# A change to a kernel

A Trainium2 kernel in Tile for eight cores. Each change is traced through the code before it is run; then its result is given, and at the end why.

## The inputs

From the reference program:

~~~python
D_MODEL = 1024
BATCH = 1
SEQ = 256
DEPTH = 2
GRID_W = 64
CTX_LEN = 256
EPS = 1e-6
ROPE_THETA = 10000.0
Q_BLOCK = 128
N_MOD = 6
CHUNK = 128
A_GROUPS = 4
A_WIDTH = 512
A_HEAD = A_WIDTH // A_GROUPS
B_WIDTH = 512
POOL_WINDOWS = (2, 4, 8, 16)
B_GROUP = B_WIDTH // len(POOL_WINDOWS)
AB_IN = 2 * A_WIDTH + B_WIDTH
AB_OUT = A_WIDTH + B_WIDTH
HEAD_DIM = 64
C_HEADS = 8
C_KV_HEADS = 2
C_Q = C_HEADS * HEAD_DIM
C_KV = C_KV_HEADS * HEAD_DIM
D_HEADS = 8
D_NOPE = 64
D_ROPE = 32
D_V = 64
Q_RANK = 384
KV_RANK = 256
OFF_KC = C_Q
OFF_VC = OFF_KC + C_KV
OFF_CQ = OFF_VC + C_KV
OFF_CKV = OFF_CQ + Q_RANK
OFF_KR = OFF_CKV + KV_RANK
CD_IN = OFF_KR + D_ROPE
CD_OUT = C_HEADS * HEAD_DIM + D_HEADS * D_V
D_FF = 2816
N_EXPERTS = 8
TOP_K = 2
D_FF_EXPERT = 2816
kernel_name = "hybrid_diffusion_prefix_trunk"
_drawn_inputs = setup_float32
def setup_float32(seed: int = 0) -> dict:
    key = jax.random.key(0)
    ks = iter(jax.random.split(key, 32))
    n_even = (DEPTH + 1) // 2
    n_odd = DEPTH // 2
    D = D_MODEL
    def nrm(shape, scale):
        return scale * jax.random.normal(next(ks), shape, jnp.float32)
    def gain(shape):
        return 1.0 + 0.1 * jax.random.normal(next(ks), shape, jnp.float32)
    return {
        "x": nrm((BATCH, SEQ, D), 1.0),
        "c": nrm((BATCH, D), 1.0),
        "ctx": nrm((BATCH, CTX_LEN, D), 1.0),
        "c_ctx": nrm((D,), 1.0),
        "ada_w": nrm((DEPTH, D, N_MOD * D), D ** -0.5),
        "ada_b": nrm((DEPTH, N_MOD * D), 0.02),
        "ab_w_in": nrm((n_even, D, AB_IN), D ** -0.5),
        "a_v_gain": gain((n_even, A_WIDTH)),
        "a_w_s": nrm((n_even, A_GROUPS, CHUNK, CHUNK), CHUNK ** -0.5),
        "a_b_s": gain((n_even, A_GROUPS, CHUNK)),
        "b_w_pool": nrm((n_even, len(POOL_WINDOWS), B_GROUP, B_GROUP), B_GROUP ** -0.5),
        "b_scale": gain((n_even, B_WIDTH)),
        "ab_w_out": nrm((n_even, AB_OUT, D), AB_OUT ** -0.5),
        "ffn_w_gate": nrm((n_even, D, D_FF), D ** -0.5),
        "ffn_w_up": nrm((n_even, D, D_FF), D ** -0.5),
        "ffn_w_down": nrm((n_even, D_FF, D), D_FF ** -0.5),
        "cd_w_in": nrm((n_odd, D, CD_IN), D ** -0.5),
        "c_q_gain": gain((n_odd, HEAD_DIM)),
        "c_k_gain": gain((n_odd, HEAD_DIM)),
        "d_cq_gain": gain((n_odd, Q_RANK)),
        "d_ckv_gain": gain((n_odd, KV_RANK)),
        "d_w_uq": nrm((n_odd, Q_RANK, D_HEADS * (D_NOPE + D_ROPE)), Q_RANK ** -0.5),
        "d_w_ukv": nrm((n_odd, KV_RANK, D_HEADS * (D_NOPE + D_V)), KV_RANK ** -0.5),
        "cd_w_out": nrm((n_odd, CD_OUT, D), CD_OUT ** -0.5),
        "moe_router": nrm((n_odd, D, N_EXPERTS), D ** -0.5),
        "moe_w_gate": nrm((n_odd, N_EXPERTS, D, D_FF_EXPERT), D ** -0.5),
        "moe_w_up": nrm((n_odd, N_EXPERTS, D, D_FF_EXPERT), D ** -0.5),
        "moe_w_down": nrm((n_odd, N_EXPERTS, D_FF_EXPERT, D), D_FF_EXPERT ** -0.5),
        "final_gain": gain((D,)),
    }
def setup_float32(seed=0):
    import zlib
    import numpy as np
    out = dict(_drawn_inputs(seed))
    spreads = {}
    factors = {'c_q_gain': 8.0, 'c_k_gain': 7.016, 'd_cq_gain': 3.794}
    for name, (base, spread) in spreads.items():
        noise = np.random.default_rng([zlib.crc32(name.encode()), seed]).standard_normal(out[name].shape)
        drawn = base * np.exp(spread * noise) if base else spread * noise
        out[name] = __import__('jax').numpy.asarray(drawn.astype(out[name].dtype))
    for name, factor in factors.items():
        out[name] = (out[name] * factor).astype(out[name].dtype)
    return out
def setup_inputs():
    return {k: jnp.asarray(v).astype(jnp.bfloat16) for k, v in setup_float32(0).items()}
~~~

## The kernel

This version passes the check below. Parts that the changes do not touch are left out, as marked.

~~~python
import numpy as np
import concourse.bass as bass
from concourse import mybir
BF = mybir.dt.bfloat16
F32 = mybir.dt.float32
H = mybir.dt.float16
I32 = mybir.dt.int32
ACT = mybir.ActivationFunctionType
OP = mybir.AluOpType
AX = mybir.AxisListType
G = [list(range(8))]
A8 = ("core_a", "core_b", "hbm")
EPS = 1e-6
NE = 8
FS = 352
MT = [(0, 128), (128, 128), (256, 96)]
MX = [0, 128, 224]
def input_shard_spec():
    return {
        "ada_w": (None, None, A8),
        "ada_b": (None, A8),
        "a_w_s": (None, None, ("core_b", "hbm"), None),
# ... lines 23 to 27 left out
        "moe_w_up": (None, None, None, A8),
        "moe_w_down": (None, None, A8, None),
    }
def _pool_table():
    t = np.zeros((8, 96, 4, 64), np.float32)
    for r in range(8):
        s = min(max(32 * r - 8, 0), 208)
        for g, w in enumerate((2, 4, 8, 16)):
            for i in range(32):
# ... lines 37 to 42 left out
                for v in range(2):
                    t[r, 48 * v + pos - s, g, 32 * v + i] -= 1.0
    return t
def _rope(rot):
    ax = rot // 2
    t = np.arange(256)
    inv = 10000.0 ** (-np.arange(0, ax, 2, dtype=np.float32) / ax)
    ang = np.concatenate([(t // 64)[:, None] * inv, (t % 64)[:, None] * inv], -1).astype(np.float32)
    return np.cos(ang), np.sin(ang)
def _rope_table():
    out = np.zeros((8, 64, 192), np.float32)
    cc, sc = _rope(64)
    cd, sd = _rope(32)
    for r in range(8):
        sl = slice(32 * r, 32 * r + 32)
        out[r, :32, 0:64] = np.concatenate([cc[sl], cc[sl]], 1)
        out[r, :32, 64:128] = np.concatenate([-sc[sl], sc[sl]], 1)
# ... lines 60 to 62 left out
        out[r, 32:, 128:160] = 1.0
    return out
def kernel(tc, ins, outs):
    nc = tc.nc
    V, S, T, P = nc.vector, nc.scalar, nc.tensor, nc.gpsimd
# ... lines 68 to 72 left out
    def sbpool(name, **kw):
        p = tc.sbuf_pool(name=name, bufs=1, **kw)
        es.append(p)
        return p.__enter__()
    wp = sbpool("wts")
    pers = sbpool("pers")
    cur = [pers]
    def phase(name):
        if cur[0] is not pers:
            es.pop().__exit__(None, None, None)
        cur[0] = sbpool(name, reuse_waits="tile") if name else pers
    psp = tc.psum_pool(name="ps", bufs=8)
    pp = psp.__enter__()
    def bank(dt=F32):
        return pp.tile([128, 512 if dt == F32 else 1024], dt, name="bank", tag="bank")
    PERS = set("cm zero iota1 iotaf eps dum xc s16a s16b vrow rtb gqk rtr ident triu onesD ones1 ct cth sil silf vec mine0 mine1 mt0 mt1 mods0 mods1 "
               "sc1_0 sc2_0 sc1_1 sc2_1 xT tmp sq hN rb h2 h1 rtf hb hm lg top nv0 ex".split())
    nrs = [0]
    def table(f, src=None):
        return S.activation(dum[:], eps[0:1, 0:1] if src is None else src, f, bias=eps[0:1, 0:1], scale=0.0)
    def rsq(dst, src, after=None):
        nrs[0] += 1
        t = at(list(dst.shape), F32, f"rsq{nrs[0]}")
        i = S.activation(t[:], src, ACT.Sqrt, bias=eps[0:dst.shape[0], 0:1])
        if after is not None:
            tc.add_manual_dep(i.ins, after.ins.name, NOSYNC, reason="table order")
        V.reciprocal(dst, t[:])
    def wt(shape, off, name, dt=BF):
        return wp.tile(shape, dt, name=name, tag=name, offset=off)
    def at(shape, dt, name, **kw):
        return (pers if name in PERS else cur[0]).tile(shape, dt, name=name, tag=name, **kw)
# ... lines 104 to 111 left out
    NOSYNC = mybir.DependencyInfo(mybir.DependencyClass.NoSync, mybir.DependencyReason.DATA)
    SYNC = mybir.DependencyInfo(mybir.DependencyClass.Sync, mybir.DependencyReason.DATA)
    gate = [None]
    depth = [2]
    def ldw(out, in_):
        i = ld(out=out, in_=in_)
        if gate[0] is not None:
            tc.add_manual_dep(i.ins, gate[0].ins.name, SYNC, reason="bulk load behind the exchange")
        if len(bulk) >= depth[0]:
            tc.add_manual_dep(i.ins, bulk[-depth[0]].ins.name, SYNC, reason="bulk load depth")
        bulk.append(i)
    def lds(out, in_):
        i = ld(out=out, in_=in_)
        tc.add_manual_dep(i.ins, bulk[-1].ins.name, NOSYNC, reason="small load behind the bulk load")
    xd, cd_ = ins["x"], ins["ctx"]
    vrow = at([96, 128], BF, "vrow")
    def lds2(out, in_):
        lds(out, in_)
    la = nc.scalar.dma_start
    GU = 11328
    DN = 6144
    w_ada0 = wt([128, 8, 768], 40960, "w_ada0")
    w_in = [wt([128, 8, 512], 8192 * i, f"w_in{i}") for i in range(3)]
    w_out = wt([128, 8, 1024], 24576, "w_out")
    w_fg = wt([128, 8, FS], 5 * GU, "w_fg")
    w_fu = wt([128, 8, FS], 5 * GU + 5632, "w_fu")
    w_fd = wt([128, 3, 1024], 6 * GU, "w_fd")
    w_ada1 = wt([128, 8, 768], 6 * GU + DN, "w_ada1")
# ... lines 140 to 143 left out
    def kp(src):
        return src.rearrange("(k p) n -> p k n", p=128)
    ada = ins["ada_w"]
    cm = at([128, 256], H, "cm")
# ... lines 148 to 150 left out
    def rows(p):
        return nc.s_assert_within(32 * p - 8 + 8 * ((7 - p) // 7) - 8 * (p // 7), 0, 208), nc.s_assert_within(128 * (p // 4), 0, 128)
    def own(p):
        return nc.s_assert_within(8 - 8 * ((7 - p) // 7) + 8 * (p // 7), 0, 16)
    def vload(a, b, src, q=nc.sync.dma_start):
        q(out=vrow[a:b, :], in_=src.rearrange("(k p) -> k p", p=128))
# ... lines 157 to 161 left out
    ld(out=cm[:], in_=c_mat[:])
    ldw(out=w_ada0[:, 0:4, :], in_=kp(ada[0, 0:512, :]))
    gpid = nc.gpsimd.partition_id()
    chunks = ((ld, pid, xd, tx), (nc.gpsimd.dma_start, gpid, cd_, tcx))
    for q, p, src, tt in chunks:
        q(out=tt[:], in_=src[0, bass.ds(rows(p)[1], 128), :])
    ldw(out=w_ada0[:, 4:8, :], in_=kp(ada[0, 512:1024, :]))
    for v, (q, p, src, tt) in enumerate(chunks):
        q(out=th[48 * v:48 * v + 48, :], in_=src[0, bass.ds(rows(p)[0], 48), :])
    win = ins["ab_w_in"]
    def ld_in(i):
        for h in range(2):
            ldw(out=w_in[i][:, 4 * h:4 * h + 4, :], in_=kp(win[0, 512 * h:512 * h + 512, 512 * i:512 * i + 512]))
    w_gu = [wt([128, 16 * FS], e * GU, f"w_gu{e}") for e in range(NE)]
    w_dn = [wt([128, 3, 1024], 8 * GU + e * DN, f"w_dn{e}") for e in range(NE)]
    def ld_down(dst, src):
        ldw(out=dst[:, 0:2, :], in_=src[0:256, :].rearrange("(m p) n -> p m n", p=128))
        ldw(out=dst[0:96, 2, :], in_=src[256:352, :])
    def ld_gu(es_, parts=(0, 1)):
        for e in es_:
            for a in parts:
                nm = ("moe_w_gate", "moe_w_up")[a]
                ldw(out=w_gu[e][:, 8 * FS * a:8 * FS * a + 8 * FS].rearrange("p (k n) -> p k n", k=8), in_=kp(ins[nm][0, e]))
    ld_in(1)
    idh = cm[:, 0:128]
# ... lines 187 to 219 left out
    def warm(n, after, bk_=None):
        ps = bank() if bk_ is None else bk_
        for i in range(n):
            m_ = T.matmul(ps[:], zero[:], iotaf[:], start=True, stop=True)
            tc.add_manual_dep(m_.ins, after.ins.name, SYNC, reason="clock keep-alive")
    mis = []
    def ada_mods(l, w):
# ... lines 227 to 236 left out
        mi = V.tensor_add(m[:], pv[:, :, 0:2], t[:])
        mis.append(mi)
        every = at([128, 8, 12], F32, f"mods{l}")
        gather(every[:], m[:].rearrange("p i v -> p (i v)"), "R p f -> S p R f", src=mi)
        M = every[:].rearrange("p r (i v) -> p (r i) v", v=2)
# ... lines 242 to 244 left out
        V.tensor_scalar_add(sc2[:], M[:, 32:40, :], 1.0)
        return dict(sh1=M[:, 0:8, :], sc1=sc1, g1=M[:, 16:24, :], sh2=M[:, 24:32, :], sc2=sc2, g2=M[:, 40:48, :])
    def xchg(out, in_, src=None, **kw):
        with tc.collective(replica_groups=G, shared_outs=[out], sems=1) as cc:
            (recv,) = cc.sems
            inc = cc.remote_dma_broadcast_einops(out, in_, remote_sem=recv, **kw)
            gate[0] = src or cc.last_trigger
            cc.wait_inc(recv, inc, acquire=[out])
    def xchg2(outs_, ins_, src=None, **kw):
        with tc.collective(replica_groups=G, shared_outs=[o[:] for o in outs_], sems=2) as cc:
            incs = [cc.remote_dma_broadcast_einops(o[:], i, remote_sem=r, **kw) for o, i, r in zip(outs_, ins_, cc.sems)]
            gate[0] = src or cc.last_trigger
            for o, r, n in zip(outs_, cc.sems, incs):
                cc.wait_inc(r, n, acquire=[o[:]])
    def gather(out, in_, pat, src=None, **kw):
        xchg(out, in_, src, repeat=pat, **kw)
    def a2a(out, in_, src=None, pat="R p S f -> S p R f"):
        xchg(out, in_, src, rearrange=pat)
# ... lines 263 to 266 left out
    def msq(i):
        t, n = tiles[i]
        return S.activation(junk[0:n, :], t[0:n, :], ACT.Square, scale=1.0 / 32, accum_out=ms[0:n, i:i + 1])
    msq(0)
    msq(1)
# ... lines 272 to 280 left out
    pt = at([96, 4, 64], H, "pt")
    lds(pt[:], c_pool[bass.ds(pid, 1), :, :, :].rearrange("a p g t -> (a p) g t"))
    bsb = at([128, 4, 32], BF, "bsb")
    lds(bsb[:], ins["a_b_s"][0:1].flatten().partition_broadcast(128).rearrange("a (g p) -> a g p", g=4))
# ... lines 285 to 287 left out
    for h in range(2):
        ldw(out=w_out[:, 4 * h:4 * h + 4, :], in_=kp(wo[0, 512 * h:512 * h + 512, :]))
    ldw(out=w_fg[:], in_=kp(ins["ffn_w_gate"][0]))
    ldw(out=w_fu[:], in_=kp(ins["ffn_w_up"][0]))
    ld_down(w_fd, ins["ffn_w_down"][0])
    V.tensor_copy(triu[:], cm[:, 128:256])
    hCH = [at([128, 8, 128], H, "hC0"), at([128, 8, 128], H, "hC1"), at([128, 8, 96], H, "hH")]
    def token_t(i):
# ... lines 296 to 298 left out
        tc.add_manual_dep(ti.ins, mis[0].ins.name, NOSYNC, reason="modulation vectors first")
# ... lines 300 to 303 left out
        if i:
            S.copy(out=hCH[i][:], in_=pv[:, :, 0:n])
        else:
            V.tensor_copy(hCH[i][:], pv[:, :, 0:n])
    token_t(0)
# ... lines 309 to 318 left out
    V.tensor_copy(xT[:].rearrange("p k (v t) -> p k v t", v=2),
                  pv[:, :, 0:96].rearrange("p k (v t) -> p k v t", v=2)[:, :, :, bass.ds(own(nc.vector.partition_id()), 32)])
    hH = hCH[2][:].rearrange("p k (v t) -> p k v t", v=2)
    def mod1(ap, k, v, eng):
        sc, sh = m0["sc1"][:, k, v:v + 1], m0["sh1"][:, k, v:v + 1]
        if eng == 2:
            P.tensor_scalar(ap, ap, sc, sh, OP.mult, OP.add)
        elif eng:
            S.activation(ap, ap, ACT.Identity, bias=sh, scale=sc)
        else:
            V.tensor_scalar(ap, ap, sc, sh, OP.mult, OP.add)
    for v in range(2):
# ... lines 331 to 346 left out
    for g in range(4):
        for k in range(8):
            T.matmul(pu[:, g, :], w_in[0][:, k, 128 * g:128 * g + 128], hH[:, k, :, bass.ds(oT_, 32)], start=(k == 0), stop=(k == 7), skip_group_check=True)
    ug = at([128, 4, 64], F32, "ug")
    ugi = S.activation(ug[:], pu, ACT.Gelu)
# ... lines 352 to 364 left out
    zb = at([96, 512], H, "zb")
    S.copy(out=zb[:], in_=psz[0:96, :])
    cat = at([128, 8, 64], H, "cat")
    psp_ = bank()
# ... lines 369 to 371 left out
    pool_t = at([128, 4, 64], H, "pool_t")
    S.copy(out=pool_t[:], in_=ppv)
    wsv = at([128, 2, 4, 32], H, "wsv")
    for v in range(2):
# ... lines 376 to 391 left out
    def vb(a):
        return a.unsqueeze(3).to_broadcast([128, 8, 2, 32])
    def v4(a):
        return a.rearrange("p k (v t) -> p k v t", v=2)
    last = [None]
    sq = at([128, 8, 64], BF, "sq")
# ... lines 398 to 400 left out
    def resid(pss_, g, n=64, sc=None, st=None, np_=4, out=None, sh=None, wm=(0, 0)):
        st = bank() if st is None else st
        w = 8 // np_
        def bc(a, q):
            if n == 64:
                return a[:, q, :].unsqueeze(3).to_broadcast([128, q.stop - q.start, 2, 32])
            return a[:, q, 0:1].to_broadcast([128, q.stop - q.start, 32])
        def v4(a, q):
            return a[:, q, 0:n].rearrange("p k (v t) -> p k v t", v=2) if n == 64 else a[:, q, 0:n]
        for h in range(0, 8, w):
            q = slice(h, h + w)
            pv = pss_[h // 4][:, 0:4 * n].rearrange("p (k t) -> p k t", k=4)
            z = slice(h % 4, h % 4 + w)
            V.tensor_mul(v4(tmp, q), v4(pv, z), bc(g, q))
            last[0] = V.tensor_add(xT[:, q, 0:n], xT[:, q, 0:n], tmp[:, q, 0:n])
            si = S.activation(sq[:, q, 0:n], xT[:, q, 0:n], ACT.Square)
            for k in range(h, h + w):
                T.matmul(st[:, 0:n], onesD[:], sq[:, k, 0:n], start=(k == 0), stop=(k == 7))
            if wm[h // 4] and h % 4 == 4 - w:
                warm(wm[h // 4], si)
        V.tensor_mul(v4(xc, slice(0, 8)), v4(xT, slice(0, 8)), bc(sc, slice(0, 8)))
        rsq(rb[:, 0:n], st[:, 0:n])
        for h in (0, 4):
            q = slice(h, h + 4)
            last[0] = V.tensor_mul(hN[:, q, 0:n], xc[:, q, 0:n], rb[:, 0:n].unsqueeze(1).to_broadcast([128, 4, n]))
            if sh is not None:
                last[0] = V.tensor_add(v4(hN if out is None else out, q), v4(hN, q), bc(sh, q))
    pm2 = [bank(), bank()]
    for b_ in pm2:
# ... lines 430 to 435 left out
    resid(pm2, m0["g1"], 64, m0["sc2"], out=h2, sh=m0["sh2"], wm=(0, 9))
    table(ACT.Silu, rb[0:1, 0:1])
    warm(4, last[0])
    phase("ph_ffn")
    H2 = [at([128, 8, 256], H, f"H2{h}") for h in range(2)]
    xchg2(H2, [h2[:, 4 * h:4 * h + 4, :].rearrange("p k t -> p (k t)") for h in range(2)], src=last[0], repeat="R p f -> S p R f")
    ldw(out=w_ada1[:], in_=kp(ada[1]))
    for h in range(2):
        ldw(out=w_cd[:, 4 * h:4 * h + 4, :], in_=kp(ins["cd_w_in"][0, 512 * h:512 * h + 512, :]))
    ldw(out=w_uq[:], in_=kp(ins["d_w_uq"][0]))
    ldw(out=w_ukv[:], in_=kp(ins["d_w_ukv"][0]))
    vload(64, 72, ins["final_gain"][:], lds2)
    vload(72, 75, ins["d_cq_gain"][0, :], lds2)
    vload(75, 77, ins["d_ckv_gain"][0, :], lds2)
    rtb = at([64, 192], F32, "rtb")
    lds(rtb[:], c_rope[bass.ds(pid, 1), :, :].rearrange("a p t -> (a p) t"))
    gqk = at([64, 4, 64], BF, "gqk")
    for i, nm in enumerate(("c_q_gain", "c_k_gain")):
# ... lines 454 to 462 left out
    for m, (o, n) in enumerate(MT):
        pg, pu_ = bank(), bank()
        for w, ps in ((w_fg, pg), (w_fu, pu_)):
            for k in range(8):
                T.matmul(ps[0:n, :], w[:, k, o:o + n], H2v[k // 4][:, :, k % 4, :], start=(k == 0), stop=(k == 7))
        S.activation(sg[0:n, :], pg[0:n, :], ACT.Silu)
        V.tensor_mul(fact[0:n, m, :], sg[0:n, :], pu_[0:n, :])
    table(ACT.Sqrt, fact[0:1, 2, 0:1])
# ... lines 471 to 474 left out
    for hf in range(2):
        for j in range(4 * hf, 4 * hf + 4):
# ... lines 477 to 480 left out
            if j % 2:
                pi = S.copy(out=part[hf][:, :, j % 4, :], in_=src)
            else:
                V.tensor_copy(part[hf][:, :, j % 4, :], src)
    xchg2(fr, [p[:].rearrange("p s j t -> p s (j t)") for p in part], src=pi, rearrange="R p S f -> S p R f")
    co = ins["cd_w_out"][0]
    ldw(out=w_co[0:64, :, :], in_=co[0:512, :].rearrange("(r p) n -> p r n", p=64))
    ldw(out=w_co[64:128, :, :], in_=co[512:1024, :].rearrange("(r p) n -> p r n", p=64))
    ld_gu(range(0, 2))
    for hf in range(2):
        ps = bank()
        for r in range(8):
            T.matmul(ps[:, 0:256], idh, fr[hf][:, r, :], start=(r == 0), stop=(r == 7))
        psf.append(ps)
        if hf == 0:
            warm(3, pi)
# ... lines 497 to 509 left out
    tc.add_manual_dep(ci.ins, last[0].ins.name, NOSYNC, reason="late load")
    zp = []
    for a, b in ((1152, 1440), (768, 1152), (512, 768), (0, 512)):
        ps = bank()
        for k in range(8 if a else 4):
            T.matmul(ps[0:64, 0:b - a], h1[:, k, :], w_cd[:, k, a:b], start=(k == 0), stop=(k == 7))
        zp.append(ps)
    zA, zB, zC, zD = [z[0:64, :] for z in zp]
    pk = at([64, 8, 448], H, "pk")
# ... lines 519 to 527 left out
    S.activation(cn[:, 384:640], zA[:, 0:256], ACT.Copy, scale=st1[:, 11:12])
    S.copy(out=krs[:], in_=zA[:, 256:288])
    zn = at([64, 10, 64], H, "zn")
    sqr = at([64, 10, 64], H, "sqr")
    qi = [None]
    def qk_norm(z, a, b):
        qi[0] = S.activation(sqz[:, a:b, :], z, ACT.Square, scale=0.125)
        V.tensor_reduce(st1[:, a:b], sqz[:, a:b], AX.X, OP.add)
        rsq(st1[:, a:b], st1[:, a:b])
        V.tensor_mul(zn[:, a:b], z, st1[:, a:b].unsqueeze(2).to_broadcast([64, b - a, 64]))
        V.tensor_mul(sqr[:, a:b, 0:32], zn[:, a:b, 32:64], tabs[:, 1, a:b, 0:32])
        V.tensor_mul(sqr[:, a:b, 32:64], zn[:, a:b, 0:32], tabs[:, 1, a:b, 32:64])
        V.tensor_mul(zn[:, a:b], zn[:, a:b], tabs[:, 0, a:b])
# ... lines 541 to 552 left out
    for a in range(2):
        ps = bank()
        for k in range(3):
            T.matmul(ps[0:64, 0:384], cnT[:, k, :], w_uq[:, k, 384 * a:384 * a + 384], start=(k == 0), stop=(k == 2))
        qd.append(ps[0:64, 0:384].rearrange("p (h d) -> p h d", d=96))
    kvp = []
    for a in range(2):
        ps = bank()
        for k in range(2):
            T.matmul(ps[0:64, :], cnT[:, 3 + k, :], w_ukv[:, k, 512 * a:512 * a + 512], start=(k == 0), stop=(k == 1))
        kvp.append(ps[0:64, :].rearrange("p (h d) -> p h d", h=4))
    krr = at([64, 2, 32], F32, "krr")
    P.tensor_mul(krr[:, 0, 0:16], krs[:, 16:32], rtb[:, 160:176])
# ... lines 566 to 569 left out
    ai = V.tensor_add(pk[:, :, 0:64], zn[:, 0:8], sqr[:, 0:8])
    ci = S.copy(out=pk[:, :, 128:192].rearrange("p (a b) d -> p a b d", a=2),
           in_=zC[:, 128:256].rearrange("p (a d) -> p a d", a=2).unsqueeze(2).to_broadcast([64, 2, 4, 64]))
    tc.add_manual_dep(ci.ins, qi[0].ins.name, NOSYNC, reason="norms first")
    qr = at([64, 8, 2, 32], F32, "qr")
    qs = at([64, 8, 32], F32, "qs")
    def rt(a, b):
        return rtb[:, a:b].unsqueeze(1).to_broadcast([64, 8, b - a])
    for a in range(2):
        q4 = slice(4 * a, 4 * a + 4)
        S.copy(out=qs[:, q4], in_=qd[a][:, :, 64:96])
        S.copy(out=pk[:, q4, 192:256], in_=qd[a][:, :, 0:64])
    P.tensor_mul(qr[:, :, 0, 0:16], qs[:, :, 16:32], rt(160, 176))
    P.tensor_mul(qr[:, :, 0, 16:32], qs[:, :, 0:16], rt(176, 192))
    P.tensor_mul(qr[:, :, 1, :], qs[:], rt(128, 160))
    ri_ = V.tensor_add(pk[:, :, 256:288], qr[:, :, 0, :], qr[:, :, 1, :])
    tc.add_manual_dep(ri_.ins, ai.ins.name, NOSYNC, reason="last on the path")
    for a in range(2):
        q4 = slice(4 * a, 4 * a + 4)
        S.copy(out=pk[:, q4, 384:448], in_=kvp[a][:, :, 64:128])
        pi = S.copy(out=pk[:, q4, 288:352], in_=kvp[a][:, :, 0:64])
    rk = at([64, 8, 448], H, "rk")
    ti = table(ACT.Exp, pk[0:1, 7, 288:289])
    a2a(rk[:], pk[:], src=ri_)
    warm(8, pi)
    ld_gu([2, 3])
    ld_gu([4], [0])
    v2 = at([128, 4, 128], H, "v2")
    for i, vo in enumerate((128, 384)):
        for b in range(2):
            P.tensor_copy(v2[64 * b:64 * b + 64, :, 64 * i:64 * i + 64], rk[:].rearrange("p (c b) f -> p c b f", b=2)[:, :, b, vo:vo + 64])
    pq = bank(H)
    for r in range(8):
        T.transpose(pq[:, 64 * r:64 * r + 64], rk[:, r, 0:128], idh[0:64, 0:64])
    qT = [at([64, 256], H, "qT0"), at([96, 256], H, "qT1")]
    kT = [at([64, 512], H, "kT0"), at([96, 512], H, "kT1")]
    V.tensor_copy(qT[0][:].rearrange("p (r t) -> p r t", r=8), pq[0:64, 0:512].rearrange("p (r t) -> p r t", r=8)[:, :, 0:32])
    S.copy(out=kT[0][:], in_=pq[64:128, 0:512])
    pq, pk_ = bank(H), bank(H)
    for r in range(8):
        T.transpose(pq[0:96, 32 * r:32 * r + 32], rk[0:32, r, 192:288], idh[0:32, 0:32])
    for r in range(8):
        T.transpose(pk_[0:96, 64 * r:64 * r + 64], rk[:, r, 288:384], idh[0:64, 0:64])
    V.tensor_copy(qT[1][:], pq[0:96, 0:256])
    S.copy(out=kT[1][:], in_=pk_[0:96, 0:512])
    oT = at([128, 8, 32], H, "oT")
    mx = at([128, 4], F32, "mx")
    sm = at([128, 4], F32, "sm")
    pr = [at([128, 512], H, f"pr{c}") for c in range(4)]
    prT = [at([128, 4, 128], H, f"prT{c}") for c in range(4)]
    scs = []
    prev = [None]
    def score(c):
        i, b = c // 2, c % 2
        sc = (64, 96)[i] ** -0.5
        ps = bank()
        T.matmul(ps[:], qT[i][:, 128 * b:128 * b + 128], kT[i][:], start=True, stop=True)
        scs.append(ps)
        r_ = V.tensor_reduce(mx[:, c:c + 1], ps[:], AX.X, OP.max)
        if prev[0] is not None:
            tc.add_manual_dep(r_.ins, prev[0].ins.name, NOSYNC, reason="softmax order")
        m_ = prev[0] = V.tensor_scalar_mul(mx[:, c:c + 1], mx[:, c:c + 1], -sc)
        e_ = S.activation(pr[c][:], ps[:], ACT.Exp, bias=mx[:, c:c + 1], scale=sc, accum_out=sm[:, c:c + 1])
        return e_, m_
    e0, m1_ = score(0)
    e1, _ = score(1)
    score(2)
    score(3)
    pso = bank()
    for c in range(4):
        i, b = c // 2, c % 2
        V.reciprocal(sm[:, c:c + 1], sm[:, c:c + 1])
        V.tensor_scalar_mul(pr[c][:], pr[c][:], sm[:, c:c + 1])
        pt_ = bank(H)
        for r in range(4):
            T.transpose(pt_[:, 128 * r:128 * r + 128], pr[c][:, 128 * r:128 * r + 128], idh)
        if b:
            S.copy(out=prT[c][:].rearrange("p r q -> p (r q)"), in_=pt_[:, 0:512])
        else:
            V.tensor_copy(prT[c][:].rearrange("p r q -> p (r q)"), pt_[:, 0:512])
        for r in range(4):
            T.matmul(pso[64 * i:64 * i + 64, 128 * b:128 * b + 128], v2[:, r, 64 * i:64 * i + 64], prT[c][:, r, :], start=(r == 0), stop=(r == 3), skip_group_check=True)
        if b:
            oi = V.tensor_copy(oT[64 * i:64 * i + 64].rearrange("p r t -> p (r t)"), pso[64 * i:64 * i + 64, 0:256])
    ro = at([128, 8, 32], H, "ro")
    table(ACT.Sqrt, prT[3][0:1, 0, 0:1])
    a2a(ro[:], oT[:], src=oi)
    ld_gu([4], [1])
    ld_gu([5])
    pm2 = [bank(), bank()]
    for j in range(8):
        for r in range(8):
            T.matmul(pm2[j // 4][:, 32 * (j % 4):32 * (j % 4) + 32], w_co[:, r, 128 * j:128 * j + 128], ro[:, r, :], start=(r == 0), stop=(r == 7), skip_group_check=True)
    resid(pm2, m1["g1"], 32, m1["sc2"], sh=m1["sh2"])
    table(ACT.Exp, rb[0:1, 0:1])
    psl = bank()
    for k in range(8):
        T.matmul(psl[0:32, 0:8], hN[:, k, 0:32], rtf[:, k, :], start=(k == 0), stop=(k == 7))
    hb = at([128, 8, 32], H, "hb")
    S.copy(out=hb[:], in_=hN[:, :, 0:32])
    pst = bank(H)
    for k in range(8):
        T.transpose(pst[0:32, 128 * k:128 * k + 128], hb[:, k, :], idh)
    hm = at([32, 1032], H, "hm")
    S.copy(out=hm[:, 0:512], in_=pst[0:32, 0:512])
    S.copy(out=hm[:, 512:1024], in_=pst[0:32, 512:1024])
    lg = at([32, 8], F32, "lg")
    V.tensor_copy(lg[:], psl[0:32, 0:8])
    top = at([32, 8], F32, "top")
    V.max(top[:], lg[:])
    nv0 = at([32, 2], F32, "nv0")
    V.tensor_scalar_mul(nv0[:, 0:1], top[:, 0:1], -1.0)
    ex = at([32, 8], F32, "ex")
    S.activation(ex[:], lg[:], ACT.Exp, bias=nv0[:, 0:1])
    V.scalar_tensor_tensor(lg[:], lg[:], top[:, 1:2], ex[:], OP.is_ge, OP.mult)
    V.tensor_reduce(nv0[:, 1:2], lg[:], AX.X, OP.add)
    V.reciprocal(nv0[:, 1:2], nv0[:, 1:2])
    hi = V.tensor_scalar_mul(hm[:, 1024:1032], lg[:], nv0[:, 1:2])
    table(ACT.Silu, hm[0:1, 1024:1025])
    phase("ph_moe")
    hall = at([128, 2, 1032], H, "hall")
    gather(hall[:], hm[:], "R (p b) f -> S (R p) b f", sizes={"b": 2}, src=hi)
    depth[0] = 4
    def ld_dn(e):
        src = ins["moe_w_down"][0, e]
        ldw(out=w_dn[e][:, 0:2, :], in_=src[0:256, :].rearrange("(m p) n -> p m n", p=128))
        ldw(out=w_dn[e][:, 2, :], in_=src[224:352, :])
    for e in range(2):
        ld_dn(e)
    ld_gu([6])
    for e in range(2, 4):
        ld_dn(e)
    ld_gu([7])
    for e in range(4, 8):
        ld_dn(e)
    psp.__exit__(None, None, None)
    with tc.psum_pool(name="mps", bufs=1) as mp:
        pp = [mp.tile([128, 4, 256], F32, name=f"pp{i}", tag=f"pp{i}") for i in range(3)]
        gb = [mp.tile([128, 512], F32, name=f"gb{i}", tag=f"gb{i}") for i in range(2)]
        two = [p[:].rearrange("p a n -> p (a n)")[:, 512 * h:512 * h + 512] for p in pp for h in range(2)]
        bk = two[0:4] + [g[:] for g in gb] + two[4:6]
        ET = mybir.EngineType
        ri = at([1, 24], I32, "ri")
        sizes = (1, 256, 4, 2, 1024)
        for z, v in enumerate(sizes):
            V.memset(ri[0:1, 16 + z:17 + z], v)
        why = "the counts are clamped to 1..256 and the starts to 256..768 just before the load"
        def vals(eng, a, b, lo, hi):
            return nc.values_load_multi_w_load_instructions(ri[0:1, a:b], engines=[eng], min_val=lo, max_val=hi,
                                                            skip_runtime_bounds_check_because=why)[1]
        const = {}
        for nm, et in (("pe", ET.PE), ("act", ET.Activation), ("dve", ET.DVE)):
            z = 1 if nm == "pe" else 5
            const[nm] = dict(zip(sizes, vals(et, 16, 16 + z, 1, 1024)))
        sgm = [at([128, 256], F32, f"sgm{i}") for i in range(2)]
        for i in range(2):
            P.memset(sgm[i][:], 0.0)
        for i in (4, 5):
            T.matmul(bk[i], zero[:], iotaf[:], start=True, stop=True)
        mk = at([128, 2, 8], BF, "mk")
        V.tensor_scalar(mk[:], hall[:, :, 1024:1032], 0.0, None, OP.is_gt)
        rkp = bk[0][:, 0:24].rearrange("p (a e) -> p a e", a=3)
        T.matmul(rkp[:, 2, :], ones1[:], mk[:, 0, :], start=True, stop=False, skip_group_check=True)
        T.matmul(rkp[:, 2, :], ones1[:], mk[:, 1, :], start=False, stop=True, skip_group_check=True)
        T.matmul(rkp[:, 0, :], triu[:], mk[:, 0, :], start=True, stop=True, skip_group_check=True)
        T.matmul(rkp[:, 1, :], ones1[:], mk[:, 0, :], start=True, stop=False, skip_group_check=True)
        T.matmul(rkp[:, 1, :], triu[:], mk[:, 1, :], start=False, stop=True, skip_group_check=True)
        V.tensor_scalar(ri[:, 0:8], rkp[0:1, 2, :], 1.0, 256.0, OP.max, OP.min)
        r1 = at([128, 2, 8], F32, "r1")
        V.scalar_tensor_tensor(r1[:], rkp[:, 0:2, :], 1.0, mk[:], OP.add, OP.mult)
        cnt = at([128, 8], F32, "cnt")
        cnti = V.tensor_copy(cnt[:], rkp[:, 2, :])
        smt = at([128, 4, 256], H, "smt")
        yc = [at([128, 4, 1024], H, f"yc{i}") for i in range(2)]
        sub = tc.sbuf_pool(name="sub1", bufs=1, reuse_waits="tile")
        cur[0] = sub.__enter__()
        pe_t = [at([128, 2, 256], BF, f"pe{e}") for e in range(4)]
        mul = [None]
        yc0 = [None]
        def onehot(e):
            for b in range(2):
                i = V.tensor_scalar(pe_t[e % 4][:, b, :], iota1[:], r1[:, b, e:e + 1], None, OP.is_equal)
                if mul[0] is not None:
                    tc.add_manual_dep(i.ins, mul[0].ins.name, NOSYNC, reason="after the product")
        onehot(0)
        gt = at([128, 2, 8], F32, "gt")
        mkf = at([128, 2, 8], F32, "mkf")
        cum = at([128, 9], F32, "cum")
        V.memset(cum[:, 0:1], 0.0)
        one8 = at([128, 8], F32, "one8")
        V.memset(one8[:], 1.0)
        V.tensor_tensor_scan(cum[:, 1:9], one8[:], cnt[:], 0.0, OP.mult, OP.add)
        V.tensor_scalar(ri[:, 8:16], cum[0:1, 0:8], 512.0, 256.0, OP.min, OP.add)
        onehot(1)
        regs = {}
        cnts = {}
        def shapes(nm, en, base, pats):
            eng, c = {"pe": T, "act": S, "dve": V}[en], const[en]
            full = [[(c.get(a, a) if isinstance(a, int) else a, c.get(b, b) if isinstance(b, int) else b) for a, b in p + [(1, 1)] * (4 - len(p))]
                    for p in pats]
            for q in range(0, 8, 4):
                eng.move_shape([eng.shape_register(base + q + z) for z in range(4)], full[q:q + 4])
            regs[nm] = [eng.shape_register(base + q) for q in range(8)]
        for nm, et in (("pe", ET.PE), ("act", ET.Activation), ("dve", ET.DVE)):
            cnts[nm] = vals(et, 0, 8, 1, 256)
        shapes("pe", "pe", 0, [[(1, v)] for v in cnts["pe"]])
        shapes("act", "act", 0, [[(1, v), (256, 4)] for v in cnts["act"]])
        shapes("act1", "act", 8, [[(1, v)] for v in cnts["act"]])
        def later_shapes():
            for nm, et, base in (("dve", ET.DVE, 0), ("act", ET.Activation, 16)):
                offs = vals(et, 8, 16, 256, 768)
                shapes(nm + "_in", nm, base, [[(1, v), (256, 4), (0, 2)] for v in cnts[nm]])
                shapes(nm + "_out", nm, base + 8, [[(1, v), (1024, 4), (o, 2)] for v, o in zip(cnts[nm], offs)])
        hg = [at([128, 8, 256], BF, f"hg{i}") for i in range(2)]
        fa = [at([128, 3, 256], BF, f"fa{i}") for i in range(3)]
        def gather_mm(e, g, pb=None):
            pb = pp[0] if pb is None else pb
            for a in range(4):
                k = 4 * g + a
                for b in range(2):
                    T.matmul(pb[:, a, :].shape_from_register(regs["pe"][e]), hall[:, b, 128 * k:128 * k + 128],
                             pe_t[e % 4][:, b, :].shape_from_register(regs["pe"][e]), start=(b == 0), stop=(b == 1), skip_group_check=True)
            dst = hg[e % 2][:, 4 * g:4 * g + 4, :]
            S.activation(dst.shape_from_register(regs["act"][e]), pb[:].shape_from_register(regs["act"][e]), ACT.Copy)
        ng = [0]
        def gu_mm(e, m):
            o = MX[m]
            pb = gb[ng[0] % 2][:].rearrange("p (a n) -> p a n", a=2)
            ng[0] += 1
            for a in range(2):
                for k in range(8):
                    T.matmul(pb[:, a, :].shape_from_register(regs["pe"][e]), w_gu[e][:, (8 * a + k) * FS + o:(8 * a + k) * FS + o + 128],
                             hg[e % 2][:, k, :].shape_from_register(regs["pe"][e]), start=(k == 0), stop=(k == 7), skip_group_check=True)
            s_ = sgm[m % 2]
            S.activation(s_[:].shape_from_register(regs["act1"][e]), pb[:, 0, :].shape_from_register(regs["act1"][e]), ACT.Silu)
            mul[0] = V.tensor_mul(fa[e % 3][:, m, :], s_[:], pb[:, 1, :])
            if m == 1 and yc0[0] is not None:
                tc.add_manual_dep(mul[0].ins, yc0[0].ins.name, NOSYNC, reason="bank first")
            if m == 2:
                V.memset(fa[e % 3][0:32, 2, :], 0.0)
        def spread(pb):
            return pb[:].unsqueeze(1).to_broadcast([128, 4, 4, 256])
        def down_mm(e, g, pb=None):
            pb = pp[1 + g] if pb is None else pb
            for a in range(4):
                j = 4 * g + a
                for m in range(3):
                    T.matmul(pb[:, a, :].shape_from_register(regs["pe"][e]), w_dn[e][:, m, 128 * j:128 * j + 128],
                             fa[e % 3][:, m, :].shape_from_register(regs["pe"][e]), start=(m == 0), stop=(m == 2), skip_group_check=True)
            if g:
                S.activation(yc[g][:].shape_from_register(regs["act_out"][e]), spread(pb).shape_from_register(regs["act_in"][e]), ACT.Copy)
            else:
                yc0[0] = V.tensor_scalar(yc[g][:].shape_from_register(regs["dve_out"][e]), spread(pb).shape_from_register(regs["dve_in"][e]), 1.0, None,
                                         OP.mult)
        cp = at([128, 2, 8], F32, "cp")
        chi = at([128, 2, 4], F32, "chi")
        scm = at([128, 2, 512], H, "scm")
        scl = at([128, 512], H, "scl")
        gather_mm(0, 0)
        gather_mm(0, 1, pp[1])
        later_shapes()
        P.tensor_copy(gt[:], hall[:, :, 1024:1032])
        P.tensor_copy(mkf[:], mk[:])
        P.tensor_tensor(cp[:], r1[:], cum[:, 0:8].unsqueeze(1).to_broadcast([128, 2, 8]), OP.add)
        P.tensor_mul(cp[:], cp[:], mkf[:])
        def scatter_matrix(e):
            def after(i):
                tc.add_manual_dep(i.ins, mul[0].ins.name, NOSYNC, reason="after the product")
            if e == 1:
                after(V.tensor_reduce(chi[:, :, 0:1], cp[:], AX.X, OP.max))
                after(V.tensor_reduce(chi[:, :, 1:2], cp[:], AX.X, OP.add))
                after(V.tensor_reduce(chi[:, :, 3:4], gt[:], AX.X, OP.add))
                P.tensor_sub(chi[:, :, 1:2], chi[:, :, 1:2], chi[:, :, 0:1])
                after(V.tensor_tensor(cp[:], cp[:], chi[:, :, 0:1].to_broadcast([128, 2, 8]), OP.is_equal))
                P.tensor_mul(cp[:], cp[:], gt[:])
            if e == 2:
                after(V.tensor_reduce(chi[:, :, 2:3], cp[:], AX.X, OP.add))
                P.tensor_sub(chi[:, :, 3:4], chi[:, :, 3:4], chi[:, :, 2:3])
            b = (e - 2) % 2
            if e in (2, 3):
                P.tensor_scalar(scm[:, b, :], iotaf[:], chi[:, b, 0:1], chi[:, b, 2:3], OP.is_equal, OP.mult)
            if e in (4, 5):
                P.tensor_scalar(scl[:], iotaf[:], chi[:, b, 1:2], chi[:, b, 3:4], OP.is_equal, OP.mult)
                P.tensor_add(scm[:, b, :], scm[:, b, :], scl[:])
        for e in range(NE):
            more = e + 1 < NE
            gu_mm(e, 2)
            if e + 2 < NE:
                onehot(e + 2)
            if e == NE - 1:
                b7 = bk[0].bitcast(H).rearrange("p (s t) -> p s t", s=4)
                for s in range(4):
                    for b in range(2):
                        T.transpose(b7[:, s, 128 * b:128 * b + 128], scm[:, b, 128 * s:128 * s + 128], idh)
                S.copy(out=smt[:, 0:2], in_=b7[:, 0:2])
                V.tensor_copy(smt[:, 2:4], b7[:, 2:4])
            if e >= 1:
                scatter_matrix(e)
            if more:
                gather_mm(e + 1, 0)
            gu_mm(e, 0)
            if e:
                down_mm(e - 1, 0)
            if more:
                gather_mm(e + 1, 1)
            gu_mm(e, 1)
            if e:
                down_mm(e - 1, 1)
        ys = [wt([128, 4, 512], 2 * GU + 4096 * h, f"ys{h}", H) for h in range(2)]
        part2 = [wt([128, 8, 4, 32], 2 * GU + 8192 + 2048 * h, f"part2{h}", H) for h in range(2)]
        yr = [wt([128, 8, 128], 4 * GU + 2048 * h, f"yr{h}", H) for h in range(2)]
        def slots(hf, s, bi):
            pb = bk[bi].bitcast(H)[:, 512 * (s % 2):512 * (s % 2) + 512]
            for j in range(4):
                T.transpose(pb[:, 128 * j:128 * j + 128], yc[hf][:, j, 256 + 128 * s:256 + 128 * s + 128], idh)
            if s % 2:
                S.copy(out=ys[hf][:, s, :], in_=pb)
            else:
                V.tensor_copy(ys[hf][:, s, :], pb)
        def scat(hf, j):
            return bk[((4, 5), (3, 1))[hf][j // 2]][:, 256 * (j % 2):256 * (j % 2) + 256]
        def scatter(hf):
            for j in range(4):
                for s in range(4):
                    T.matmul(scat(hf, j), ys[hf][:, s, 128 * j:128 * j + 128], smt[:, s, :], start=(s == 0), stop=(s == 3), skip_group_check=True)
        def pack(hf):
            for j in range(4):
                src = scat(hf, j).rearrange("p (b s t) -> p s t b", b=2, s=8)
                dst = part2[hf][:, :, j, :].rearrange("p s (t b) -> p s t b", b=2)
                if j % 2:
                    S.copy(out=dst, in_=src)
                else:
                    i = V.tensor_copy(dst, src)
            return i
        for hf, bi in enumerate((3, 1)):
            slots(hf, 0, bi)
            slots(hf, 1, bi)
        down_mm(NE - 1, 0, pp[2])
        down_mm(NE - 1, 1, pp[1])
        for hf, bi in enumerate((6, 0)):
            slots(hf, 2, bi)
            slots(hf, 3, bi)
            scatter(hf)
            pi = pack(hf)
        xchg2(yr, [p[:].rearrange("p s j t -> p s (j t)") for p in part2], rearrange="R p S f -> S p R f")
        warm(4, pi, bk[7])
        for hf in range(2):
            for r in range(8):
                T.matmul(bk[(2, 6)[hf]][:, 0:128], idh, yr[hf][:, r, :], start=(r == 0), stop=(r == 7))
        table(ACT.Sqrt, part2[1][0:1, 0, 3, 0:1])
# ... lines 920 to 922 left out
        for hf in range(2):
            pb = bk[3 + hf]
            S.copy(out=hb[:, 4 * hf:4 * hf + 4, :], in_=hN[:, 4 * hf:4 * hf + 4, 0:32])
            pb = pb.bitcast(H)
            for k in range(4):
                T.transpose(pb[0:32, 128 * k:128 * k + 128], hb[:, 4 * hf + k, :], idh)
            if hf:
                V.tensor_copy(hmo[hf][:], pb[0:32, 0:512])
            else:
                S.copy(out=hmo[hf][:], in_=pb[0:32, 0:512])
        xchg2(oall, [h[:] for h in hmo], repeat="R p f -> S p R f")
        for hf, q in enumerate((nc.sync, nc.scalar)):
# ... lines 935 to 939 left out
~~~

## The check

Each version is built for the chip and then run in the instruction-level simulator with its race detector on. The run must end, and the outputs must be finite and agree with the reference within bounds. A version can fail by a data race, a semaphore race, a deadlock, NaN or inf, wrong values, a read of memory that it has not written, or a refusal by the build. The simulator fills memory that was never written with NaN and refuses most reads of bytes that still belong to an earlier tile. Tile gives a tile its slot at its first write; tiles of one tag take their slots in the order in which the code first writes them, while other ready work may be reordered; a deadlock over slots is found when the kernel is built.

## Change 1, to the kernel above

~~~diff
--- before.py
+++ after.py
@@ -687,15 +687,16 @@
     hi = V.tensor_scalar_mul(hm[:, 1024:1032], lg[:], nv0[:, 1:2])
     table(ACT.Silu, hm[0:1, 1024:1025])
     phase("ph_moe")
+    def ld_dn(e):
+        src = ins["moe_w_down"][0, e]
+        P.memset(w_dn[e][0:32, 2, :].bitcast(F32), 0.0)
+        ldw(out=w_dn[e][:, 0:2, :], in_=src[0:256, :].rearrange("(m p) n -> p m n", p=128))
+        ldw(out=w_dn[e][32:128, 2, :], in_=src[256:352, :])
+    ld_dn(0)
     hall = at([128, 2, 1032], H, "hall")
     gather(hall[:], hm[:], "R (p b) f -> S (R p) b f", sizes={"b": 2}, src=hi)
     depth[0] = 4
-    def ld_dn(e):
-        src = ins["moe_w_down"][0, e]
-        ldw(out=w_dn[e][:, 0:2, :], in_=src[0:256, :].rearrange("(m p) n -> p m n", p=128))
-        ldw(out=w_dn[e][:, 2, :], in_=src[224:352, :])
-    for e in range(2):
-        ld_dn(e)
+    ld_dn(1)
     ld_gu([6])
     for e in range(2, 4):
         ld_dn(e)
@@ -762,6 +763,7 @@
         V.tensor_scalar(ri[:, 8:16], cum[0:1, 0:8], 512.0, 256.0, OP.min, OP.add)
         onehot(1)
         regs = {}
+        lastoff = []
         cnts = {}
         def shapes(nm, en, base, pats):
             eng, c = {"pe": T, "act": S, "dve": V}[en], const[en]
@@ -778,6 +780,7 @@
         def later_shapes():
             for nm, et, base in (("dve", ET.DVE, 0), ("act", ET.Activation, 16)):
                 offs = vals(et, 8, 16, 256, 768)
+                lastoff.append(offs[-1])
                 shapes(nm + "_in", nm, base, [[(1, v), (256, 4), (0, 2)] for v in cnts[nm]])
                 shapes(nm + "_out", nm, base + 8, [[(1, v), (1024, 4), (o, 2)] for v, o in zip(cnts[nm], offs)])
         hg = [at([128, 8, 256], BF, f"hg{i}") for i in range(2)]
@@ -793,20 +796,18 @@
             S.activation(dst.shape_from_register(regs["act"][e]), pb[:].shape_from_register(regs["act"][e]), ACT.Copy)
         ng = [0]
         def gu_mm(e, m):
-            o = MX[m]
+            o, w = MX[m], 128
             pb = gb[ng[0] % 2][:].rearrange("p (a n) -> p a n", a=2)
             ng[0] += 1
             for a in range(2):
                 for k in range(8):
-                    T.matmul(pb[:, a, :].shape_from_register(regs["pe"][e]), w_gu[e][:, (8 * a + k) * FS + o:(8 * a + k) * FS + o + 128],
+                    T.matmul(pb[0:w, a, :].shape_from_register(regs["pe"][e]), w_gu[e][:, (8 * a + k) * FS + o:(8 * a + k) * FS + o + w],
                              hg[e % 2][:, k, :].shape_from_register(regs["pe"][e]), start=(k == 0), stop=(k == 7), skip_group_check=True)
             s_ = sgm[m % 2]
-            S.activation(s_[:].shape_from_register(regs["act1"][e]), pb[:, 0, :].shape_from_register(regs["act1"][e]), ACT.Silu)
-            mul[0] = V.tensor_mul(fa[e % 3][:, m, :], s_[:], pb[:, 1, :])
+            S.activation(s_[0:w, :].shape_from_register(regs["act1"][e]), pb[0:w, 0, :].shape_from_register(regs["act1"][e]), ACT.Silu)
+            mul[0] = V.tensor_mul(fa[e % 3][0:w, m, :], s_[0:w, :], pb[0:w, 1, :])
             if m == 1 and yc0[0] is not None:
                 tc.add_manual_dep(mul[0].ins, yc0[0].ins.name, NOSYNC, reason="bank first")
-            if m == 2:
-                V.memset(fa[e % 3][0:32, 2, :], 0.0)
         def spread(pb):
             return pb[:].unsqueeze(1).to_broadcast([128, 4, 4, 256])
         def down_mm(e, g, pb=None):
@@ -816,6 +817,14 @@
                 for m in range(3):
                     T.matmul(pb[:, a, :].shape_from_register(regs["pe"][e]), w_dn[e][:, m, 128 * j:128 * j + 128],
                              fa[e % 3][:, m, :].shape_from_register(regs["pe"][e]), start=(m == 0), stop=(m == 2), skip_group_check=True)
+                if e == NE - 1 and a % 2:
+                    z = slice(a - 1, a + 1)
+                    if a == 1:
+                        V.tensor_copy(yc[g][:, z, bass.ds(lastoff[0], 256)], pb[:, z, :])
+                    else:
+                        S.copy(out=yc[g][:, z, bass.ds(lastoff[1], 256)], in_=pb[:, z, :])
+            if e == NE - 1:
+                return
             if g:
                 S.activation(yc[g][:].shape_from_register(regs["act_out"][e]), spread(pb).shape_from_register(regs["act_in"][e]), ACT.Copy)
             else:
~~~

### Trace

1. The diff, hunk by hunk:
   - `ld_dn` moves above the hall gather. It gains `P.memset(w_dn[e][0:32, 2, :].bitcast(F32), 0.0)` and loads `src[256:352]` to partitions 32..127 of block 2. `ld_dn(0)` now precedes the gather, and `ld_dn(1)` follows it.
   - `lastoff` is a new list, filled in `later_shapes` with `offs[-1]`, first for DVE and then for ACT.
   - `gu_mm` gets `w = 128` slices and loses `V.memset(fa[e % 3][0:32, 2, :], 0.0)`.
   - `down_mm` for e = 7 evacuates `pb` in pairs of `a` with plain copies of 256 columns at `bass.ds(lastoff[..], 256)`, then returns.

2. Down weights. For m = 2, `MX[2] = 224`, so partition p of `fa[.., 2, :]` is feature 224 + p. Partitions 0..31 repeat features 224..255, which block 1 already holds. Before, the zero was in `fa`; now it is in the weight rows 0..31. Partitions 32..127 hold features 256..351, and `src[256:352]` is 96 rows on 96 partitions. The product matches as long as `fa[0:32, 2]` is finite. It is Silu(gate) times up from real weights, with `sgm` set by `P.memset(sgm[i][:], 0.0)` and both `gb` banks filled by the `zero` matmuls. 0 times finite is 0.

3. Is the memset legal? `[32, 1024]` bf16 becomes `[32, 512]` fp32. The start is 90624 + 6144e + 4096 bytes, a multiple of 4 for every e. It is SBUF on GpSimd, which is allowed. It starts at partition 0. The DMA fills the other partitions, and the matmul reads both through the same tile `w_dn[e]`, so Tile orders them.

4. Can the early `ld_dn(0)` read, overwrite or block wrongly? `w_dn0` covers bytes 90624..96768. Which weights share that range depends on lines 140 to 143, which are left out. The projection weights loaded in the printed code are last read by the `w_co` matmuls, and those come before `hi` in the code. The write waits only for earlier readers. In the code one memset then stands in front of the gather, and that memset needs nothing from the gather. `gate[0]` is still `oi` and `depth[0]` is 2, so the load waits on older work only. There is no cycle. The later memsets, e = 1..7, also wait only on readers older than the gather.

5. `w = 128` gives `pb[0:128]`, `s_[0:128]` and `fa[..][0:128]`, identical to the full slices. The manual dependency on `mul[0]` still names the product. `fa[e % 3][:, 2, :]` gets all 256 columns from `V.tensor_mul`, so nothing relied on the removed memset except the zeroing covered in step 2.

6. Registers. `lastoff[0]` comes from `vals(ET.DVE, ...)` and is used by `V.tensor_copy`. `lastoff[1]` comes from ACT and is used by `S.copy`. Each value is on its own engine. The range is 256..768, and 768 + 256 = 1024, the row length of `yc`. `later_shapes()` runs before the loop, so both entries exist.

7. Destination contents. The last start is 256 plus the sum of the first seven counts. With two picks for each of 256 tokens the total is 512, and count 7 is at most 256, so the start is at least 512. The columns past the count land at 768 and above. `slots` reads `256 + 128 * s` up to 767, so the extra columns are never used. `slots` 0 and 1 read 256..511, below the new write, and they come first in the code. Values in 256..767 are therefore right.

8. Banks in the last `down_mm`. `pp` tiles are `[128, 4, 256]` fp32, so a = 0, 1 is one 2 KiB bank and a = 2, 3 the next. V reads the first bank, while TensorE may fill the second and S reads it later. The pairs are split by bank, so V and S do not meet. `pb` groups a = 0 and a = 1 share a bank but complete in turn. The second `start` clears bits, not data, as the Trainium skill's PSUM page says.

9. Source contents. Does `pb[:, z, :]` hold 256 written columns? The matmul destination is `pb[:, a, :].shape_from_register(regs["pe"][e])`, which is `[(1, v)]`: only v = count columns. The old evacuation read `spread(pb).shape_from_register(...)` with the same v. The new one reads all 256.

10. Who wrote columns v..255 of `pp[2]`? The call is `down_mm(NE - 1, 0, pp[2])`.
    - `gather_mm` uses `pp[0]`, or `pp[1]` once, with v columns.
    - `down_mm(e, 1)` for e = 0..6 writes `pp[2]` with count_e columns.
    - `slots(0, 0/1, 3)` fills `bk[3]`, the second half of `pp[1]`. `slots(1, .., 1)` fills `bk[1]`, in `pp[0]`.
    - `rkp` is in `bk[0]`.
    - The full-width `zero` matmuls run `for i in (4, 5)`, which are `gb[0]` and `gb[1]`, not `bk[6]` or `bk[7]`.

    So `pp[2]` is written up to the largest of the counts only. Counts sum to 512 over 8 experts, 64 on average. A count of exactly 256 would need every token to choose one expert, which random router weights do not give.

11. First failing trip: e = 7, g = 0, a = 1, `V.tensor_copy(yc[0][:, 0:2, bass.ds(lastoff[0], 256)], pb[:, 0:2, :])`. It reads columns from the largest count up to 255 of `bk[6]`. Pool `ps` was closed and `mps` opened on the same banks, so these bytes last belonged to a `bank` tile, or were never written. The discarded destination does not help, because the read itself is refused. `pp[1]` has the same gap in its first half, `bk[2]`, for g = 1.

12. Could a matmul with `start=True` write the whole bank? No. It clears `has_written` over the zero region and leaves the bytes, so the tail stays foreign.

13. Weighing: the moved load, the weight zeroing, the registers, the `yc` ranges and the bank pairing all close. The fixed 256-column read of `pp[2]` does not close, and it is met on every schedule. The forecast is a refused read of another tile's or unwritten PSUM bytes at the last expert's evacuation.

Verdict before the run: it reads memory that it has not written, or goes out of bounds (chance of passing: 14 in 100).

### Result

The version read memory that it had not written, or went out of bounds.

~~~text
concourse.bass_interp.WorkerFailure: Worker process crashed during simulation: 1 (exit code 1), 2 (exit code 1), 3 (exit code 1), 4 (exit code 1), 5 (exit code 1), 6 (exit code 1), 7 (exit code 1), 8 (exit code 1)
Worker 1 raised RuntimeError: Attempt to read data for psum tensor pp2_1526 (id: 73) accessed memory that's potentially conflicting with
- bank_977 (line 87, id: 32)
- bank_1306 (line 87, id: 63)
- bank_1458 (line 87, 
~~~

## Trying a fix

Step 11 found it: `pp2_1526` is `pp[2]`, read over 256 columns by the last expert's first copy. The named `bank_977`, `bank_1306` and `bank_1458` are earlier owners of its bytes beyond the written counts; the message is cut there. The second call has the same gap in `pp[1]`.

~~~diff
--- before.py
+++ after.py
@@ -813,9 +813,11 @@
         def down_mm(e, g, pb=None):
             pb = pp[1 + g] if pb is None else pb
+            def fit(x):
+                return x if e == NE - 1 else x.shape_from_register(regs["pe"][e])
             for a in range(4):
                 j = 4 * g + a
                 for m in range(3):
-                    T.matmul(pb[:, a, :].shape_from_register(regs["pe"][e]), w_dn[e][:, m, 128 * j:128 * j + 128],
-                             fa[e % 3][:, m, :].shape_from_register(regs["pe"][e]), start=(m == 0), stop=(m == 2), skip_group_check=True)
+                    T.matmul(fit(pb[:, a, :]), w_dn[e][:, m, 128 * j:128 * j + 128],
+                             fit(fa[e % 3][:, m, :]), start=(m == 0), stop=(m == 2), skip_group_check=True)
                 if e == NE - 1 and a % 2:
                     z = slice(a - 1, a + 1)
~~~

For expert 7 every down matmul now writes 256 columns, so both calls fill what the plain copies read. Its source is filled too: `V.tensor_mul` writes all 256 columns of `fa`, from initialised `sgm` and `gb`. The extra results are finite and land at 768 or above in `yc`, which `slots` never reads. The bank pairs are unchanged. A fault in the dynamic `yc` writes or the moved weight load could still have been hidden, but neither looks likely. Chance of passing: 86 in 100.

The patched version passed the check.

The run confirms that the reads of `pp[2]` and `pp[1]` are closed and that no second fault was hidden; the patched version was not run on a chip. It cures the fault: expert 7's matmuls write every column that the copies read. It gives up the count-shaped width of those 24 matmuls. The printed loop `for i in (4, 5)`, which writes whole banks once, is another place to mend.

## Why change 1 failed

The deciding rule is the check's refusal of a read of bytes that still belong to an earlier tile. Before the change the evacuation was shaped by the same count as the matmuls, and the full-width `V.tensor_mul` was covered by filling `gb` through `for i in (4, 5)`. By the code, a chip (not run) would have copied stale words into unused columns of `yc`, so there only the surplus was touched.

The trace in hindsight. The forecast before the run was right. Steps 9 to 11 decided it: the count-shaped destination against the 256-column read, with the full-width zero matmuls reaching only `gb[0]` and `gb[1]`. Step 4 rests on left-out tile offsets, and it says so. Step 10 sets aside a count of exactly 256 as unlikely; the result agrees for `pp[2]`, since a full width there would have left no gap. The gap that step 11 names in `bk[2]` is of the same kind, and the patched version closes it with the same lines. The passing run also bears out, in the simulator, the early load, the zeroed weight rows, the offsets and the bank pairing.

To carry over. When a count-shaped evacuation of PSUM is replaced by a fixed-width copy, check that every element that the copy reads was written under the current tile. The discarded destination of the surplus columns does not spare the read from the check.
